# A change to a kernel

A Trainium2 kernel in Tile. Each change is traced through the code before it is run; then its result is given, and at the end why.

## The inputs

From the reference program:

~~~python
D_MODEL = 1024
BATCH = 1
SEQ = 1024
DEPTH = 1
MEM_LEN = 256
HEAD_DIM = 64
Q_BLOCK = 128
EPS = 1e-6
SB_HEADS = 8
SB_WIDTH = SB_HEADS * HEAD_DIM
DIL_CONFIG = ((128, 1), (512, 4), (2048, 16))
N_DIL_GROUPS = 3
DIL_HEADS_PER_GROUP = 4
DIL_HEADS = N_DIL_GROUPS * DIL_HEADS_PER_GROUP
DIL_WIDTH = DIL_HEADS * HEAD_DIM
DIL_OUT_WIDTH = DIL_HEADS_PER_GROUP * HEAD_DIM
DIL_STREAM_KEYS = 128
ALIBI_MAX_BIAS = 8.0
MEM_HEADS = 4
MEM_HEAD_DIM = 128
MEM_WIDTH = MEM_HEADS * MEM_HEAD_DIM
N_BRANCHES = 3
IN_WIDTH = 3 * SB_WIDTH + 3 * DIL_WIDTH + MEM_WIDTH
IN_SPLITS = (SB_WIDTH, 2 * SB_WIDTH, 3 * SB_WIDTH,
             3 * SB_WIDTH + DIL_WIDTH, 3 * SB_WIDTH + 2 * DIL_WIDTH, 3 * SB_WIDTH + 3 * DIL_WIDTH)
PEER_HEADS = 8
PEER_KEYS = 128
PEER_EXPERTS = PEER_KEYS * PEER_KEYS
PEER_TOPK = 16
PEER_QDIM = 256
PEER_HALF = PEER_QDIM // 2
PEER_CHUNK = 128
kernel_name = 'hybrid_sb_dilated_mem_peer_block'
_drawn_inputs = setup_inputs
def setup_inputs(seed: int = 0) -> dict:
    key = jax.random.key(seed)
    ks = jax.random.split(key, 24)
    D = D_MODEL
    def nrm(k, shape, scale):
        return jax.random.normal(k, shape, jnp.float32) * scale
    def gain(k, n):
        return 1.0 + 0.02 * jax.random.normal(k, (DEPTH, n), jnp.float32)
    return {
        'x': nrm(ks[0], (BATCH, SEQ, D), 1.0),
        'mem': nrm(ks[1], (BATCH, MEM_LEN, D), 1.0),
        'g_mix': gain(ks[2], D),
        'g_mem': gain(ks[3], D),
        'w_in': nrm(ks[4], (DEPTH, D, IN_WIDTH), D ** -0.5),
        'w_mem_kv': nrm(ks[5], (DEPTH, D, 2 * MEM_WIDTH), D ** -0.5),
        'g_q_dil': gain(ks[6], HEAD_DIM),
        'g_k_dil': gain(ks[7], HEAD_DIM),
        'g_q_mem': gain(ks[8], MEM_HEAD_DIM),
        'g_k_mem': gain(ks[9], MEM_HEAD_DIM),
        'w_o_sb': nrm(ks[10], (DEPTH, SB_WIDTH, D), SB_WIDTH ** -0.5),
        'w_o_dil': nrm(ks[11], (DEPTH, DIL_OUT_WIDTH, D), DIL_OUT_WIDTH ** -0.5),
        'w_o_mem': nrm(ks[12], (DEPTH, MEM_WIDTH, D), MEM_WIDTH ** -0.5),
        'w_gate': nrm(ks[13], (DEPTH, D, N_BRANCHES * D), D ** -0.5),
        'b_gate': nrm(ks[14], (DEPTH, N_BRANCHES * D), 0.02),
        'w_out': nrm(ks[15], (DEPTH, D, D), D ** -0.5),
        'g_ffn': gain(ks[16], D),
        'w_peer_q': nrm(ks[17], (DEPTH, D, PEER_HEADS * PEER_QDIM), D ** -0.5),
        'peer_subkeys': nrm(ks[18], (DEPTH, PEER_HEADS, 2, PEER_KEYS, PEER_HALF), PEER_HALF ** -0.5),
        'peer_u': nrm(ks[19], (DEPTH, PEER_EXPERTS, D), D ** -0.5),
        'peer_v': nrm(ks[20], (DEPTH, PEER_EXPERTS, D), (PEER_HEADS * PEER_TOPK) ** -0.5),
    }
def setup_inputs(seed=0):
    import zlib
    import numpy as np
    out = dict(_drawn_inputs(seed))
    spreads = {}
    factors = {'g_mix': 5.316,
     'g_mem': 8.0,
     'g_q_dil': 8.0,
     'g_k_dil': 8.0,
     'g_q_mem': 8.0,
     'g_k_mem': 8.0,
     'b_gate': 8.0,
     'g_ffn': 42.388}
    for name, (base, spread) in spreads.items():
        noise = np.random.default_rng([zlib.crc32(name.encode()), seed]).standard_normal(out[name].shape)
        drawn = base * np.exp(spread * noise) if base else spread * noise
        out[name] = __import__('jax').numpy.asarray(drawn.astype(out[name].dtype))
    for name, factor in factors.items():
        out[name] = (out[name] * factor).astype(out[name].dtype)
    return out
~~~

## The kernel

This version passes the check below. Parts that the changes do not touch are left out, as marked.

~~~python
from contextlib import ExitStack
import concourse.bass as bass
import concourse.tile as tile
from concourse import mybir
from concourse._compat import with_exitstack
F32 = mybir.dt.float32
BF = mybir.dt.bfloat16
I32 = mybir.dt.int32
U32 = mybir.dt.uint32
AF = mybir.ActivationFunctionType
OP = mybir.AluOpType
AX = mybir.AxisListType.X
PSUM = bass.MemoryType.PSUM
DRAM = bass.MemoryType.DRAM
D = 1024
T = 1024
NT = T // 128
KD = D // 128
MEM = 256
EPS = 1e-6
HUGE = 1e30
SLOPES = [2.0 ** (-8.0 * (i + 1) / 12.0) for i in range(12)]
DIL = ((1, 1), (4, 4), (16, 7))
NB_SB = 12
F32R = mybir.dt.float32r
MANUAL = dict(engines={mybir.EngineType.Activation})
GROUPS = (2, 2, 2, 2)
DENSE = (3, 4, 5)
ND = len(DENSE)
GATES = 3
PAUSE = 4
RG = 3
LAG = 1
RATE = (3500,) * 8
SPLIT = (0,)
AHEAD = 2
GMAX = max(GROUPS)
NMAX = GMAX * 128
QB = 8
SETS = {AF.Exp: "natural_log_exp_and_others", AF.Ln: "natural_log_exp_and_others",
        AF.Gelu: "gelu_and_others", AF.Tanh: "gelu_and_others"}
class Pipe:
    def __init__(self):
        self.items = []
    def tick(self):
        for it in list(self.items):
            f = it.pop(0)
            if f is not None:
                f()
            if not it:
                self.items.remove(it)
    def push(self, *parts):
        self.items.append(list(parts))
    def flush(self):
        while self.items:
            self.tick()
@with_exitstack
def block_kernel(ctx: ExitStack, tc: tile.TileContext, io):
    nc = tc.nc
    pool = lambda name, bufs, **kw: ctx.enter_context(tc.tile_pool(name=name, bufs=bufs, **kw))
    gat = pool("gat", 12)
    gw = pool("gw", 2)
    keep = pool("keep", 4)
    tk = pool("tk", 1)
    ps = pool("ps", 4, space=PSUM)
    pg = pool("pg", 1, space=PSUM)
    dram = pool("dram", 1, space=DRAM)
    ctx.enter_context(tc.manual_schedule(**MANUAL))
    onehot = keep.tile([96, 32], BF, bufs=1)
    iota = keep.tile([128, 128], F32, bufs=1)
    front = ctx.enter_context(ExitStack())
    pool = lambda name, bufs: front.enter_context(tc.tile_pool(name=name, bufs=bufs))
    const = pool("const", 1)
    wp = pool("wp", 5)
    big = pool("big", 5)
    act = pool("act", 1)
    kvp = pool("kvp", 1)
    tmp = pool("tmp", 2)
    small = pool("small", 2)
    gm = pool("gm", 4)
    TD = ND * 128
    cost = [0.0]
    table = [None]
    def bank():
        return ps.tile([128, 512], F32, name="bank")
    def mm(out, lhsT, rhs, **kw):
        n = 1
        for d in rhs.shape[1:]:
            n *= d
        cost[0] += 4 * (n / 2.4 + 2.5) * out.shape[0] / 128
        nc.tensor.matmul(out, lhsT, rhs, **kw)
    def flip(out, in_):
        cost[0] += 120
        nc.tensor.transpose(out, in_, ident)
    def actf(out, in_, f, **kw):
        s = SETS.get(f)
        if s and table[0] != s:
            nc.scalar.preload_act_table_set(s)
            table[0] = s
        nc.scalar.activation(out, in_, f, **kw)
    nc.gpsimd.iota(iota, pattern=[[1, 128]], base=0, channel_multiplier=0,
                   allow_small_or_imprecise_dtypes=True)
    dmat = const.tile([128, 128], F32)
    nc.gpsimd.iota(dmat, pattern=[[1, 4], [4, 32]], base=0, channel_multiplier=0,
                   allow_small_or_imprecise_dtypes=True)
    rows = keep.tile([128, 4], F32, bufs=1)
    rint = keep.tile([128, 2], I32, bufs=1)
    nc.gpsimd.iota(rint[:, 0:1], pattern=[[0, 1]], base=0, channel_multiplier=1)
    nc.vector.tensor_scalar(rint[:, 1:2], rint[:, 0:1], 31, None, op0=OP.bitwise_and)
    nc.vector.tensor_scalar(rint[:, 0:1], rint[:, 0:1], 5, None, op0=OP.logical_shift_right)
    nc.vector.tensor_copy(rows[:, 0:2], rint)
    nc.vector.tensor_scalar(rows[:, 1:2], rows[:, 1:2], 4.0, None, op0=OP.mult)
    nc.vector.tensor_add(rows[:, 2:3], rows[:, 0:1], rows[:, 1:2])
    nc.vector.tensor_scalar(dmat, dmat, rows[:, 2:3], None, op0=OP.subtract)
    ident = keep.tile([128, 128], F32, bufs=1)
    nc.vector.tensor_scalar(ident, dmat, 0.0, None, op0=OP.is_equal)
    diagneg = const.tile([128, 128], F32)
    nc.vector.tensor_scalar(diagneg, dmat, 0.0, -HUGE, op0=OP.is_le, op1=OP.mult)
    ntri = const.tile([128, 128], F32)
    nc.vector.tensor_scalar(ntri, dmat, 0.0, -1.0, op0=OP.is_le, op1=OP.mult)
    eps = const.tile([128, 1], F32)
    nc.vector.memset(eps, EPS)
    none = const.tile([128, 1], F32)
    nc.vector.memset(none, -1.0)
    nones = none.to_broadcast([128, 128])
    ones = const.tile([128, 128], F32)
    nc.vector.memset(ones, 1.0)
    ones64 = const.tile([128, 128], F32)
# ... lines 129 to 131 left out
    pj = tmp.tile([96, 32], I32, name="onm")
    nc.gpsimd.iota(pj, pattern=[[-1, 32]], base=0, channel_multiplier=1)
    nc.vector.tensor_scalar(pj, pj, 31, None, op0=OP.bitwise_and)
    nc.vector.tensor_scalar(onehot, pj, 0.0, None, op0=OP.is_equal)
    gofs, gwid, gnum, o = [], [], [], 0
    for dil, nb in DIL:
        gofs.append(o)
        gwid.append(128 if dil == 1 else 32)
        gnum.append(nb + 1 if dil == 1 else min(NT, nb + GMAX))
        o += gnum[-1] * gwid[-1]
    EW = max(o, 2 * NMAX, 2 * MEM)
    gaps = const.tile([128, o], F32)
    def gap_tables():
        d32 = tmp.tile([128, 32], F32, name="on")
        nc.vector.tensor_scalar(d32, iota[:, :32], 4.0, rows[:, 1:2], op0=OP.mult, op1=OP.subtract)
        for (dil, nb), o, w, num in zip(DIL, gofs, gwid, gnum):
            diff = dmat if dil == 1 else d32
            for bd in range(num):
                c = o + (num - 1 - bd) * w
                t = gaps[:, c:c + w]
                bad = tmp.tile([128, 128], F32, name="on")[:, :w]
                b2 = tmp.tile([128, 128], F32, name="onm")[:, :w]
# ... lines 154 to 157 left out
                if dil > 4:
                    gi = small.tile([128, 32], I32, name="gi")
# ... lines 160 to 164 left out
    vecs = const.tile([128, io["vecs"].shape[1]], F32)
    nc.scalar.dma_start(vecs, io["vecs"])
    g_mix, g_mem = vecs[:, 0:8], vecs[:, 8:16]
    b_gate = vecs[:, 16:40]
    gq_dil, gk_dil = vecs[:, 40:41], vecs[:, 41:42]
    gq_mem, gk_mem = vecs[:, 42:43], vecs[:, 43:44]
    hb = const.tile([128, 24], F32)
    nc.vector.tensor_scalar(hb, b_gate, 0.5, None, op0=OP.mult)
    gs = const.tile([128, 2], F32)
    nc.vector.tensor_scalar(gs[:, 0:1], gq_dil, 0.125, None, op0=OP.mult)
    nc.vector.tensor_scalar(gs[:, 1:2], gq_mem, 128.0 ** -0.5, None, op0=OP.mult)
    qpad = const.tile([128, 6, NMAX], F32)
    for i in range(6):
        h0 = 64 if i % 2 == 0 else 0
        nc.vector.memset(qpad[h0:h0 + 64, i, :], 0.0)
    c_sbk = dram.tile([4, 128, T], F32, name="c_sbk")
    c_sbv = dram.tile([4, 128, NT, 128], F32, name="c_sbv")
    c_dk = dram.tile([6, 128, T], F32, name="c_dk")
    c_dv = dram.tile([2, 128, NT, 128], F32, name="c_dv")
    c_dvc = dram.tile([4, T // 4, 4, 128], F32, name="c_dvc")
    c_mem = dram.tile([128, 2048], F32, name="c_mem")
    xres = dram.tile([NT, 128, D], F32, name="xres")
    b3d = dram.tile([NT, 4, 3, 32, D], BF, name="b3d")
    h2d = dram.tile([ND, 128, KD, 128], F32, name="h2d")
    seld = dram.tile([ND, 128, 3, 128], F32, name="seld")
    gd = dram.tile([TD // 32, 128, 128, 32], F32, name="gd")
    def load(out, src):
        nc.sync.dma_start(out, src)
    BR = ((0, 4), (4, 2), (6, 4))
    def weight_order(gidx):
        split = gidx in SPLIT
        every = slice(0, 8)
        if gidx == 0:
            for h in range(8):
                yield "w_kv", h, every, split and h < 4
        for p in range(4):
            for x in range(3):
                yield "w_in", 4 * x + p, every, split and x < 2
        for pp in range(2):
            for g in range(3):
                for x in range(3):
                    yield "w_in", NB_SB + 6 * x + 2 * g + pp, every, split and x < 2
            for h in range(2):
                yield "w_in", NB_SB + 18 + 2 * pp + h, every, split
        for n in range(8):
            for br, (k0, nk) in enumerate(BR):
                yield "w_gate", br * 8 + n, every, split
                yield "w_o", n, slice(k0, k0 + nk), False
        for c in range(8):
            yield "w_out", c, every, False
        for hp in range(16):
            yield "w_pq", hp, every, split
    def halves(hi, lo, src):
        actf(hi, src, AF.Copy)
        nc.vector.tensor_sub(lo, src, hi)
        return hi, lo
    def spare():
        return gat.tile([128, D], F32, name="uv").bitcast(F32R)
    class Weights:
        def __init__(self, gidx):
            self.order = weight_order(gidx)
            self.ready = []
            self.ahead = 1 if gidx == 0 else 2
        def prepare(self):
            e = next(self.order, None)
            if e is None:
                return
            key, i, ks, split = e
            w = wp.tile([128, 8, 128], F32, name="w")
            w = w[:, :ks.stop - ks.start]
            load(w, io[key][i][:, ks])
            if split:
                w = halves(*(spare().rearrange("p (k c) -> p k c", k=8) for _ in range(2)), w)
            self.ready.append((key, i, w))
        def __call__(self, key, i):
            while len(self.ready) <= self.ahead:
                n = len(self.ready)
                self.prepare()
                if len(self.ready) == n:
                    break
            k, j, w = self.ready.pop(0)
            assert (k, j) == (key, i), (k, j, key, i)
            return w
    def rstd_rows(ssq, n, dim):
        y = tmp.tile([128, NMAX], F32, name="rs")
        ms = tmp.tile([128, NMAX], F32, name="ms")
        nc.vector.tensor_scalar(ms[:, :n], ssq, 1.0 / dim, EPS, op0=OP.mult, op1=OP.add)
        actf(y[:, :n], ssq, AF.Ln, scale=1.0 / dim, bias=eps)
        actf(y[:, :n], y[:, :n], AF.Exp, scale=-0.5)
        a = tmp.tile([128, NMAX], F32, name="sq")
        actf(a[:, :n], y[:, :n], AF.Square)
        nc.vector.scalar_tensor_tensor(a[:, :n], a[:, :n], -0.5, ms[:, :n], op0=OP.mult, op1=OP.mult)
        nc.vector.scalar_tensor_tensor(y[:, :n], a[:, :n], 1.5, y[:, :n], op0=OP.add, op1=OP.mult)
        return y
    def norm_T(xT, n, gain, out):
        p = bank()
        for k in range(KD):
            sq = tmp.tile([128, NMAX], F32, name="sq")
            actf(sq[:, :n], xT[:, k, :n], AF.Square)
            mm(p[:, :n], ones, sq[:, :n], start=k == 0, stop=k == KD - 1)
        yield
        y = rstd_rows(p[:, :n], n, D)
        for k in range(KD):
            nc.vector.scalar_tensor_tensor(out[:, k, :n], xT[:, k, :n], gain[:, k:k + 1], y[:, :n],
                                           op0=OP.mult, op1=OP.mult)
        yield
    def proj_T(w, h, n):
        p = bank()
        if type(w) is tuple:
            wh, wl = w
            for k in range(KD):
                hh, hl = (x[:, k % 4, :n] for x in h[1][k // 4])
                mmr(p[:, :n], wh[:, k, :], hh, start=k == 0, stop=False)
                mmr(p[:, :n], wl[:, k, :], hh, start=False, stop=False)
                mmr(p[:, :n], wh[:, k, :], hl, start=False, stop=k == KD - 1)
            return p
        for k in range(KD):
            mm(p[:, :n], w[:, k, :], h[0][:, k, :n], start=k == 0, stop=k == KD - 1)
        return p
    def both(gidx, h, n):
        if gidx not in SPLIT:
            return h, None
        parts = []
        for k in range(0, KD, 4):
            parts.append(tuple(spare().rearrange("p (k n) -> p k n", k=4) for _ in range(2)))
            halves(*(x[:, :, :n] for x in parts[-1]), h[:, k:k + 4, :n])
        return h, parts
    def head_norm(p, n, dim, lhs, done):
        sq = tmp.tile([128, NMAX], F32, name="sq")
        actf(sq[:, :n], p[:, :n], AF.Square)
        def part():
            q = bank()
            mm(q[:, :n], lhs, sq[:, :n], start=True, stop=True)
            done(rstd_rows(q[:, :n], n, dim))
        return part
    def proj_v(w, hT, G, v, j0):
        p = bank()
        for i in range(G):
            for k in range(KD):
                mm(p[:, i * 128:(i + 1) * 128], hT[0][:, k, i * 128:(i + 1) * 128], w[:, k, :],
                   start=k == 0, stop=k == KD - 1)
        actf(v[:, j0:j0 + G, :], p[:, :G * 128].rearrange("p (g c) -> p g c", g=G), AF.Copy)
    def memory_kv(pipe, weights, mh):
        kv = big.tile([128, 2048], F32, name="big")
        kTm = kv[:, :1024].rearrange("p (h m) -> p h m", h=4)
        vm = kv[:, 1024:].rearrange("p (m c) -> p m c", m=2)
        for h in range(4):
            p = proj_T(weights("w_kv", h), mh, MEM)
            def done(y, p=p, h=h):
                nc.vector.scalar_tensor_tensor(kTm[:, h, :], p[:, :MEM], gk_mem, y[:, :MEM],
                                               op0=OP.mult, op1=OP.mult)
            part = head_norm(p, MEM, 128, ones, done)
            pipe.tick()
            pipe.push(part)
            yield
        for h in range(4):
# ... lines 321 to 324 left out
    def stick_breaking(pipe, weights, hT, n0, G, oT):
        N = G * 128
        t0 = n0 * 128
        nl = n0 + G - 1
        for p in range(4):
            kv = big.tile([128, 2048], F32, name="big")
            kT = kv[:, :1024]
            v = kv[:, 1024:].rearrange("p (t c) -> p t c", t=NT)
            if n0:
                load(kT[:, :t0], c_sbk[p, :, :t0])
# ... lines 335 to 346 left out
            proj_v(weights("w_in", 8 + p), hT, G, v, n0)
            if nl + 1 < NT:
                nc.scalar.dma_start(c_sbk[p, :, t0:t0 + N], kT[:, t0:t0 + N])
                nc.scalar.dma_start(c_sbv[p, :, n0:n0 + G], v[:, n0:n0 + G])
            pipe.tick()
            yield
            S = tmp.tile([128, 2, NMAX], F32, name="S", bufs=1)
            box = {}
            for b in range(nl, -1, -1):
                dg = b >= n0
                c0 = (b - n0) * 128 if dg else 0
                off = c0 + 128 if dg else 0
                z = bank().rearrange("p (s n) -> p s n", s=2)
                for s in range(2):
# ... lines 361 to 365 left out
                e = tmp.tile([128, EW], F32, name="e")[:, :2 * NMAX].rearrange("p (s n) -> p s n", s=2)
# ... lines 367 to 369 left out
                sp = tmp.tile([128, 2, NMAX], F32, name="sp")
# ... lines 371 to 385 left out
                def part2(b=b, c0=c0, e=e, p=p, v=v, box=box):
                    if b == nl:
                        box["o"] = bank()
                    for s in range(2):
                        mm(box["o"][64 * s:64 * s + 64, c0:N], v[:, b, 64 * s:64 * s + 64],
                           e[:, s, c0:N], start=b == nl, stop=b == 0, skip_group_check=True)
                    if b == 0:
                        nc.vector.tensor_copy(oT[:, p, :N], box["o"][:, :N])
# ... lines 394 to 396 left out
    def dilated(pipe, weights, hT, n0, G, oT, between):
        N = G * 128
        t0 = n0 * 128
        for pp in range(2):
            ks, vs, b0s = [], [], []
            for g, (dil, nb) in enumerate(DIL):
                pr = 2 * g + pp
                b0 = max(0, n0 - nb)
                cap = min(NT, nb + GMAX)
                pool_, name = (kvp, "k0") if g == 0 else (big, "big")
                kv = pool_.tile([128, cap * 128 if g == 0 else 2048], F32, name=name)
                k = kv[:, :cap * 128]
# ... lines 409 to 411 left out
                if g == 0:
                    v = kvp.tile([128, cap, 128], F32, name="v")
# ... lines 414 to 416 left out
                else:
                    v = kv[:, 1024:].rearrange("p (h c d) -> p h c d", h=2, c=4)
                    vn = tmp.tile([128, 2, NMAX], F32, name="sp").rearrange("p s n -> p (s n)")
                    vn = vn[:, :N].rearrange("p (g c) -> p g c", c=128)
                pq = proj_T(weights("w_in", NB_SB + pr), hT, N)
                def done_q(y, pq=pq, g=g):
                    for s in range(2):
                        r = slice(64 * s, 64 * s + 64)
                        nc.vector.scalar_tensor_tensor(qpad[r, 2 * g + s, :N], pq[r, :N], gs[r, 0:1],
                                                       y[r, :N], op0=OP.mult, op1=OP.mult)
                part = head_norm(pq, N, 64, ones64, done_q)
                pipe.tick()
                pipe.push(part)
                yield
                pk = proj_T(weights("w_in", NB_SB + 6 + pr), hT, N)
                def done_k(y, pk=pk, k=k, w0=w0, pr=pr):
                    nc.vector.scalar_tensor_tensor(k[:, w0:w0 + N], pk[:, :N], gk_dil, y[:, :N],
                                                   op0=OP.mult, op1=OP.mult)
                    if n0 + G < NT:
                        nc.scalar.dma_start(c_dk[pr, :, t0:t0 + N], k[:, w0:w0 + N])
                part = head_norm(pk, N, 64, ones64, done_k)
                pipe.tick()
                pipe.push(part)
                yield
                proj_v(weights("w_in", NB_SB + 12 + pr), hT, G, vn, 0)
                if g == 0:
                    if n0 + G < NT:
                        nc.scalar.dma_start(c_dv[pp, :, n0:n0 + G], vn)
                else:
                    dst = c_dvc[pr - 2, n0 * 32:(n0 + G) * 32].rearrange("(t a) c d -> c a t d", a=32)
                    for c in range(4):
# ... lines 448 to 462 left out
            for i in range(G):
                n = n0 + i
                on = tmp.tile([128, 128], F32, name="on")
                for s in range(2):
                    j = 2 * pp + s
                    P = tmp.tile([128, EW], F32, name="e")
# ... lines 469 to 497 left out
                    mx = small.tile([128, 4], F32, name="mx", bufs=3)
# ... lines 499 to 504 left out
                    def part0(P=P, chunks=chunks, full=full, sts=[]):
                        sts.clear()
                        for c in range(0, len(chunks), 4):
                            pt = bank()
                            part = chunks[c:c + 4]
                            for x, (_, _, m, pc) in enumerate(part):
                                flip(pt[:m, x * 128:(x + 1) * 128], P[:, pc:pc + m])
                            st = tmp.tile([128, 512], F32, name="pT")
                            f = max(0, min(4, full - c))
                            if f:
                                actf(st[:, :f * 128], pt[:, :f * 128], AF.Copy)
                            for x in range(f, len(part)):
                                m = part[x][2]
                                actf(st[:m, x * 128:(x + 1) * 128], pt[:m, x * 128:(x + 1) * 128], AF.Copy)
                            sts.append(st)
                    sts = part0.__defaults__[3]
                    def part1(chunks=chunks, sts=sts, mx=mx, s=s, on=on, vs=vs):
                        oo = bank()
                        last = len(chunks) - 1
                        for x, (g, ch, m, _) in enumerate(chunks):
                            st = sts[x // 4][:, x % 4 * 128:x % 4 * 128 + 128]
                            if g == 0:
                                mm(oo[:, :64], st, vs[0][:, ch, 64 * s:64 * s + 64], start=x == 0,
                                   stop=x == last, skip_group_check=True)
                            else:
                                for c in range(4):
                                    mm(oo[32 * c:32 * c + 32, :64], st[:m, 32 * c:32 * c + 32],
# ... lines 532 to 535 left out
                    def part2(on=on, i=i, pp=pp):
                        pt = bank()
                        flip(pt[:, :128], on)
                        actf(oT[:, 4 + pp, i * 128:(i + 1) * 128], pt[:, :128], AF.Copy)
                    pipe.tick()
                    pipe.push(part0, part1, *([part2] if s else []))
                    yield
    def memory_attn(pipe, weights, hT, n0, G, oT):
        N = G * 128
        kv = big.tile([128, 2048], F32, name="big")
# ... lines 546 to 548 left out
        for h in range(4):
            pq = proj_T(weights("w_in", NB_SB + 18 + h), hT, N)
            box = {}
            def done(y, pq=pq, box=box):
                q = box["q"] = tmp.tile([128, NMAX], F32, name="q")
                nc.vector.scalar_tensor_tensor(q[:, :N], pq[:, :N], gs[:, 1:2], y[:, :N],
                                               op0=OP.mult, op1=OP.mult)
            def scores(h=h, box=box):
                z = bank().rearrange("p (g m) -> p g m", g=2)
                for i in range(G):
                    mm(z[:, i, :], box["q"][:, i * 128:(i + 1) * 128], kTm[:, h, :], start=True, stop=True)
                mx = box["mx"] = small.tile([128, 8], F32, name="mxm")
                nc.vector.tensor_reduce(mx[:, 0:G], z[:, :G, :], AX, OP.max)
                nc.vector.tensor_scalar(mx[:, 2:2 + G], mx[:, 0:G], -1.0, None, op0=OP.mult)
                P = box["P"] = tmp.tile([128, 2, MEM], F32, name="S", bufs=1)
                for i in range(G):
                    actf(P[:, i, :], z[:, i, :], AF.Exp, bias=mx[:, 2 + i:3 + i],
                         accum_out=mx[:, 4 + i:5 + i])
                nc.vector.reciprocal(mx[:, 6:6 + G], mx[:, 4:4 + G])
            def mix(h=h, box=box):
                pt = bank()
                for i in range(G):
                    for m in range(2):
                        flip(pt[:, (2 * i + m) * 128:(2 * i + m + 1) * 128],
                             box["P"][:, i, m * 128:(m + 1) * 128])
                st = tmp.tile([128, 2, NMAX], F32, name="sp").rearrange("p s n -> p (s n)")
                actf(st[:, :G * 256], pt[:, :G * 256], AF.Copy)
                box["st"] = st
            def mix2(h=h, box=box):
                st = box["st"]
                o = bank()
                for i in range(G):
                    for m in range(2):
                        mm(o[:, i * 128:(i + 1) * 128], st[:, (2 * i + m) * 128:(2 * i + m + 1) * 128],
                           vm[:, m, h * 128:(h + 1) * 128], start=m == 0, stop=m == 1)
                box["on"] = on = tmp.tile([128, 2, 128], F32, name="onm")
                for i in range(G):
                    nc.vector.tensor_scalar(on[:, i, :], o[:, i * 128:(i + 1) * 128],
                                            box["mx"][:, 6 + i:7 + i], None, op0=OP.mult)
            def back(h=h, box=box):
                pt = bank()
                for i in range(G):
                    flip(pt[:, i * 128:(i + 1) * 128], box["on"][:, i, :])
                actf(oT[:, 6 + h, :N], pt[:, :N], AF.Copy)
            part = head_norm(pq, N, 128, ones, done)
            pipe.tick()
            pipe.push(part, scores, mix, mix2, back)
            yield
    def gating(pipe, weights, hT, N, oT, mT):
        for n in range(8):
            for br, (k0, nk) in enumerate(BR):
                p = proj_T(weights("w_gate", br * 8 + n), hT, N)
                t = tmp.tile([128, EW], F32, name="e")
# ... lines 602 to 608 left out
                if br == 0:
                    nc.vector.scalar_tensor_tensor(mT[:, n, :N], t[:, :N], 1.0, y[:, :N], op0=OP.add,
                                                   op1=OP.mult)
                else:
                    nc.vector.scalar_tensor_tensor(t[:, :N], t[:, :N], 1.0, y[:, :N], op0=OP.add,
                                                   op1=OP.mult)
                    nc.vector.tensor_add(mT[:, n, :N], mT[:, n, :N], t[:, :N])
                yield 1
    def out_proj(weights, mT, n0, G, x2):
        for i in range(G):
            load(x2[:, i, :], io["x"][n0 + i])
        for c in range(8):
            w = weights("w_out", c)
# ... lines 622 to 631 left out
    def ffn_norm(x2, n0, G, h2T):
        gffn = wp.tile([128, 8, 128], F32, name="w").rearrange("p a b -> p (a b)")
        load(gffn, bass.AP(tensor=io["g_ffn"].tensor, offset=io["g_ffn"].offset,
                                        ap=[[0, 128], [1, D]]))
        h2s = []
        for i in range(G):
            h2 = big.tile([128, D], F32, name="big")
            st = small.tile([128, 4], F32, name="st")
            actf(h2, x2[:, i, :], AF.Square, accum_out=st[:, 0:1])
            actf(st[:, 1:2], st[:, 0:1], AF.Ln, scale=1.0 / D, bias=eps)
            actf(st[:, 1:2], st[:, 1:2], AF.Exp, scale=-0.5)
# ... lines 643 to 645 left out
            nc.vector.scalar_tensor_tensor(st[:, 1:2], st[:, 3:4], 1.5, st[:, 1:2], op0=OP.add, op1=OP.mult)
            nc.vector.scalar_tensor_tensor(h2, x2[:, i, :], st[:, 1:2], gffn, op0=OP.mult, op1=OP.mult)
            nc.scalar.dma_start(xres[n0 + i], x2[:, i, :])
            h2s.append(h2)
            cost[0] += 1500
            yield
        for i, h2 in enumerate(h2s):
            for k in range(0, 8, 4):
                pt = bank()
                for j in range(4):
                    flip(pt[:, j * 128:(j + 1) * 128], h2[:, (k + j) * 128:(k + j + 1) * 128])
                actf(h2T[:, k:k + 4, i * 128:(i + 1) * 128], pt.rearrange("p (a b) -> p a b", a=4), AF.Copy)
            yield
        for i, h2 in enumerate(h2s):
            n = n0 + i
            if n in DENSE:
                nc.scalar.dma_start(h2d[DENSE.index(n)], h2T[:, :, i * 128:(i + 1) * 128])
            for part in range(3 if n not in DENSE else 0):
                b = gw.tile([128, D], BF, name="part", bufs=3)
                nc.vector.tensor_copy(b, h2)
                if part < 2:
                    nc.vector.tensor_sub(h2, h2, b)
                nc.scalar.dma_start(b3d[n, :, part], b)
                cost[0] += 1000
                yield
    def top16(vals, idx, data):
        nc.vector.max(vals[:, 0:8], data)
        nc.vector.max_index(idx[:, 0:8], vals[:, 0:8], data)
        nc.vector.match_replace(data, vals[:, 0:8], data, -3e38)
        nc.vector.max(vals[:, 8:16], data)
        nc.vector.max_index(idx[:, 8:16], vals[:, 8:16], data)
    def select(pipe, weights, h2T, n0, G, out):
        N = G * 128
        subk = big.tile([128, 16, 128], F32, name="big")
        load(subk, io["subk"])
        scs = [tk.tile([128, 16, 128], F32, name=f"sc{i}") for i in range(G)]
        for hp in range(16):
            p = proj_T(weights("w_pq", hp), h2T, N)
            q = tmp.tile([128, NMAX], F32, name="q")
            actf(q[:, :N], p[:, :N], AF.Copy)
            def part(hp=hp, q=q):
                z = bank()
                for i in range(G):
                    mm(z[:, i * 128:(i + 1) * 128], q[:, i * 128:(i + 1) * 128], subk[:, hp, :],
                       start=True, stop=True)
                for i in range(G):
                    actf(scs[i][:, hp, :], z[:, i * 128:(i + 1) * 128], AF.Copy)
            pipe.tick()
            pipe.push(part)
            yield
        pipe.flush()
        side.append(topk(n0, G, scs, out))
    def topk(n0, G, scs, out):
        for i in range(G):
            s16 = tk.tile([128, 8, 2, 16], F32, name="s16")
            i16 = tk.tile([128, 8, 2, 16], U32, name="i16")
# ... lines 702 to 706 left out
            f16 = tk.tile([128, 8, 2, 16], F32, name="f16")
# ... lines 708 to 714 left out
            ts = tk.tile([128, 8, 16], F32, name="ts")
            pos = tk.tile([128, 8, 16], U32, name="pos")
# ... lines 717 to 724 left out
            far = tk.tile([128, 8, 16], U32, name="far")
# ... lines 726 to 760 left out
            pt = bank()
            if n0 + i in DENSE:
                flip(pt[:, 0:128], sel[:, 0, :])
                flip(pt[:, 128:256], sel[:, 1, :])
                flip(pt[:, 256:384], flat(ge))
                st = room[:, :384].rearrange("p (a b) -> p a b", a=3)
                actf(st, pt[:, :384].rearrange("p (a b) -> p a b", a=3), AF.Copy)
                nc.scalar.dma_start(seld[DENSE.index(n0 + i)], st)
                stored.append(n0 + i)
                yield
                continue
            flip(pt[:, 0:128], idx)
            flip(pt[:, 128:256], flat(ge))
            iT = keep.tile([128, 128], I32, name="iT")
            nc.vector.tensor_copy(iT, pt[:, 0:128])
            gT = keep.tile([128, 128], F32, name="gT")
            nc.vector.tensor_copy(gT, pt[:, 128:256])
            out.append((n0 + i, iT, gT))
            yield
    def phase1(gidx, n0, G, out):
        N = G * 128
        pipe = Pipe()
        weights = Weights(gidx)
        xT = big.tile([128, 8, NMAX], F32, name="big")
        load(xT[:, :, :N], io["xT"][:, :, n0 * 128:n0 * 128 + N])
        hT = big.tile([128, 8, NMAX], F32, name="big")
        norm = norm_T(xT, N, g_mix, hT)
        if gidx == 0:
            memT = big.tile([128, 8, MEM], F32, name="big")
            load(memT, io["memT"])
            mh = big.tile([128, 8, MEM], F32, name="big")
            yield from norm_T(memT, MEM, g_mem, mh)
# ... lines 793 to 799 left out
            yield from kv
            weights.ahead = AHEAD
            gap_tables()
        else:
            yield from norm
            hT = both(gidx, hT, N)
        oT = act.tile([128, 10, NMAX], F32, name="oT")
# ... lines 807 to 810 left out
        mT = big.tile([128, 8, NMAX], F32, name="big")
        pipe.flush()
        yield from gating(pipe, weights, hT, N, oT, mT)
        x2 = big.tile([128, GMAX, D], F32, name="big")
        yield from out_proj(weights, mT, n0, G, x2)
        h2T = big.tile([128, 8, NMAX], F32, name="big")
        yield from ffn_norm(x2, n0, G, h2T)
        yield from select(pipe, weights, both(gidx, h2T, N), n0, G, out)
    def experts(n, iT, gT):
        po = pg.tile([128, D], F32, name="po")
        late = None
        def rows_of(c):
            b3 = gw.tile([96, D], BF, name="b3")
            nc.sync.dma_start(b3, b3d[n, c].rearrange("s t d -> (s t) d"))
            return b3
        for j in range(32):
            if j == 28:
                row = gw.tile([128, D], F32, name="row", bufs=1)
                for q in range(4):
                    nc.sync.dma_start(row[32 * q:32 * q + 32],
                                      xres[n].rearrange("(c q j) d -> q c j d", c=4, q=4)[q])
            c, jj = divmod(j, QB)
            if j == 0:
                b3n = rows_of(0)
                yield
            if jj == 0:
                b3 = b3n
            if jj == 4 and c < 3:
                b3n = rows_of(c + 1)
            acts = gw.tile([128, 4], F32, name="acts")
            parts = gw.tile([128, 2, 4], F32, name="parts")
            uvs = []
            for q in range(4):
                r = q * 8 + jj
                tok = 32 * c + r
                u, v = (gat.tile([128, D], F32, name="uv") for _ in range(2))
                uvs.append(v)
                for t, rows in ((u, io["u"]), (v, io["v"].rearrange("b p d -> (b p) d"))):
                    nc.gpsimd.indirect_dma_start(out=t, out_offset=None, in_=rows,
                                                 in_offset=bass.IndirectOffsetOnAxis(ap=iT[:, tok:tok + 1],
                                                                                     axis=0))
                for hh in range(2):
                    f = slice(hh * 512, (hh + 1) * 512)
                    pb = pg.tile([128, 512], F32, name="pb", bufs=2)
                    nc.tensor.matmul(pb, onehot[:, r:r + 1].to_broadcast([96, 128]), b3[:, f], start=True,
                                     stop=True)
                    nc.vector.scalar_tensor_tensor(u[:, f], u[:, f], 1.0, pb, op0=OP.mult, op1=OP.mult,
                                                   accum_out=parts[:, hh, q:q + 1])
                if late is not None and q == 0:
                    late()
                    late = None
                if q == 3:
                    nc.vector.tensor_add(acts, parts[:, 0], parts[:, 1])
                    ge = gw.tile([128, 4], F32, name="gel")
                    actf(ge, acts, AF.Gelu)
                    wz = gw.tile([128, 4, 32], F32, name="wz")
                    nc.vector.memset(wz, 0.0)
                    nc.vector.tensor_mul(wz[:, :, j], ge, gT.rearrange("p (c q j) -> p c q j", c=4, q=4)[:, c, :, jj])
                    def late(j=j, uvs=uvs, wz=wz):
                        for hh in range(2):
                            for q in range(4):
                                nc.tensor.matmul(po[32 * q:32 * q + 32, hh * 512:(hh + 1) * 512], wz[:, q, :],
                                                 uvs[q][:, hh * 512:(hh + 1) * 512], start=j == 0,
                                                 stop=j == 31, skip_group_check=True)
                yield
        late()
        nc.vector.tensor_add(row, row, po)
        nc.scalar.dma_start(io["out"][n], row)
    def mmr(out, lhsT, rhs, **kw):
        cost[0] += rhs.shape[-1] / 2.4 + 3
        nc.tensor.matmul(out, lhsT, rhs, **kw)
    def gate_matrix():
        late = None
        for i in range(ND):
            yield i
            sl = gm.tile([128, 3, 128], F32, name="sl", bufs=1)
            nc.sync.dma_start(sl, seld[i])
            yield i
            yield i
            for tb in range(4):
                sg = [big.tile([128, 64, 32], F32, name="big") for _ in range(2)]
                for t4 in range(0, 32, 2):
                    abs_ = []
                    for x in range(2):
                        t = tb * 32 + t4 + x
                        ab = gm.tile([128, 2, 128], F32, name="ab")
                        nc.vector.tensor_scalar(ab[:, 0, :], iota, sl[:, 0, t:t + 1], sl[:, 2, t:t + 1],
                                                op0=OP.is_equal, op1=OP.mult)
                        nc.vector.tensor_scalar(ab[:, 1, :], iota, sl[:, 1, t:t + 1], None,
                                                op0=OP.is_equal)
                        abs_.append(ab)
                    if late:
                        late()
                    def late(abs_=abs_, sg=sg, t4=t4, i=i, tb=tb):
                        p = bank()[:, :256]
                        for x, ab in enumerate(abs_):
                            mm(p[:, x * 128:(x + 1) * 128], ab[:, 1, :], ab[:, 0, :], start=True, stop=True)
                        pv = p.rearrange("p (t i) -> p t i", t=2)
                        for h in range(2):
                            actf(sg[h][:, :, t4:t4 + 2].rearrange("p i t -> p t i"),
                                 pv[:, :, h * 64:(h + 1) * 64], AF.Copy)
                        if t4 == 30:
                            for h in range(2):
                                nc.scalar.dma_start(gd[i * 4 + tb, :, h * 64:(h + 1) * 64, :], sg[h])
                    yield i
                late()
                late = None
                for _ in range(PAUSE):
                    yield i
        yield ND
    C = 2
    def dense():
        st = ctx.enter_context(ExitStack())
        dp = st.enter_context(tc.tile_pool(name="dp", bufs=2))
        hh = dp.tile([128, KD, TD], F32R, name="hh", bufs=1)
        hl = dp.tile([128, KD, TD], F32R, name="hl", bufs=1)
        acc = dp.tile([128, ND, D], F32, name="acc", bufs=1)
        for i in range(ND):
            r = dp.tile([128, KD, 128], F32, name="ur")
            load(r, h2d[i])
            c = slice(i * 128, (i + 1) * 128)
            actf(hh[:, :, c], r, AF.Copy)
            nc.vector.tensor_sub(hl[:, :, c], r, hh[:, :, c])
            load(acc[:, i, :], xres[DENSE[i]])
        yield
        def split(src, name, bufs):
            r = dp.tile([128, D], F32, name=name + "r")
            load(r, src)
            hi = dp.tile([128, D], F32R, name=name + "h", bufs=bufs)
            lo = dp.tile([128, D], F32R, name=name + "l", bufs=bufs)
            actf(hi, r, AF.Copy)
            nc.vector.tensor_sub(lo, r, hi)
            return hi, lo
        us, vs, ws = {}, {}, {}
        gt = {}
        us[0] = split(io["uT"][0], "u", 2)
        for c in range(128 // C):
            for x in range(C):
                e = c * C + x
                if e % 4 == 0:
                    gt = dp.tile([128, TD // 32, 4, 32], F32, name="g")
                    load(gt, gd[:, :, e:e + 4, :].rearrange("b p i t -> p b i t"))
                if e + 1 < 128:
                    us[e + 1] = split(io["uT"][e + 1], "u", 2)
                vs[x] = split(io["v"][e], "v", C)
                uh, ul = us.pop(e)
                a = bank()
                for k in range(KD):
                    kc = slice(k * 128, (k + 1) * 128)
                    mmr(a[:, :TD], uh[:, kc], hh[:, k, :], start=k == 0, stop=False)
                    mmr(a[:, :TD], ul[:, kc], hh[:, k, :], start=False, stop=False)
                    mmr(a[:, :TD], uh[:, kc], hl[:, k, :], start=False, stop=k == KD - 1)
                w = dp.tile([128, TD], F32, name="w")
# ... lines 964 to 966 left out
                wh = dp.tile([128, TD], F32R, name="wh", bufs=C)
                wl = dp.tile([128, TD], F32R, name="wl", bufs=C)
# ... lines 969 to 984 left out
        for i in range(ND):
            nc.sync.dma_start(io["out"][DENSE[i]], acc[:, i, :])
    ready, side, stored = [], [], []
    def sides(n):
        while n and side:
            if next(side[0], 0) == 0:
                side.pop(0)
            n -= 1
    gates = gate_matrix()
    def rest():
        n0 = built = 0
        for g in range(len(GROUPS)):
            for stage in phase1(g, n0, GROUPS[g], ready):
                if stage and built < ND:
                    want = sum(n < n0 for n in DENSE)
                    while len(stored) < want:
                        sides(1)
                    for _ in range(999 if stage == 2 else RG if g == GATES else 2):
                        if built < want:
                            built = next(gates)
# ... lines 1005 to 1009 left out
    def fill(nside):
        c = cost[0]
        if next(state["filler"], 0) == 0:
            state["filler"] = None
        state["spent"] += cost[0] - c + 50
        c = cost[0]
        sides(nside)
        cost[0] = c
# ... lines 1018 to 1030 left out
def kernel(**inputs):
# ... lines 1032 to 1036 left out
    def blocks(w):
        k, n = w.shape
        return w.reshape(k // 128, 128, n // 128, 128).transpose(2, 1, 0, 3)
# ... lines 1040 to 1064 left out
    io = {k: nc.dram_tensor("in_" + k, v.shape, F32, kind="ExternalInput").ap() for k, v in arrays.items()}
    io["out"] = nc.dram_tensor("out", (NT, 128, D), F32, kind="ExternalOutput").ap()
# ... lines 1067 to 1075 left out
~~~

## The check

Each version is built for the chip and then run in the instruction-level simulator with its race detector on. The run must end, and the outputs must be finite and agree with the reference within bounds. A version can fail by a data race, a semaphore race, a deadlock, NaN or inf, wrong values, a read of memory that it has not written, or a refusal by the build. The simulator fills memory that was never written with NaN and refuses most reads of bytes that still belong to an earlier tile. Tile gives a tile its slot at its first write; tiles of one tag take their slots in the order in which the code first writes them, while other ready work may be reordered; a deadlock over slots is found when the kernel is built.

## Change 1, to the kernel above

~~~diff
--- before.py
+++ after.py
@@ -31,6 +31,12 @@
 PAUSE = 4
 RG = 3
 LAG = 1
+LA = 2
+UB = 4
+VB = 7
+R4 = 2
+NBC = 2
+POOLQ = (0, 1, 2, 3)
 RATE = (3500,) * 8
 SPLIT = (0,)
 AHEAD = 2
@@ -58,7 +64,7 @@
 def block_kernel(ctx: ExitStack, tc: tile.TileContext, io):
     nc = tc.nc
     pool = lambda name, bufs, **kw: ctx.enter_context(tc.tile_pool(name=name, bufs=bufs, **kw))
-    gat = pool("gat", 12)
+    gat = pool("gat", 1)
     gw = pool("gw", 2)
     keep = pool("keep", 4)
     tk = pool("tk", 1)
@@ -71,7 +77,7 @@
     front = ctx.enter_context(ExitStack())
     pool = lambda name, bufs: front.enter_context(tc.tile_pool(name=name, bufs=bufs))
     const = pool("const", 1)
-    wp = pool("wp", 5)
+    wp = pool("wp", 4)
     big = pool("big", 5)
     act = pool("act", 1)
     kvp = pool("kvp", 1)
@@ -80,6 +86,7 @@
     gm = pool("gm", 4)
     TD = ND * 128
     cost = [0.0]
+    spares = [0]
     table = [None]
     def bank():
         return ps.tile([128, 512], F32, name="bank")
@@ -184,6 +191,7 @@
     c_dvc = dram.tile([4, T // 4, 4, 128], F32, name="c_dvc")
     c_mem = dram.tile([128, 2048], F32, name="c_mem")
     xres = dram.tile([NT, 128, D], F32, name="xres")
+    h2r = dram.tile([NT, 128, D], F32, name="h2r")
     b3d = dram.tile([NT, 4, 3, 32, D], BF, name="b3d")
     h2d = dram.tile([ND, 128, KD, 128], F32, name="h2d")
     seld = dram.tile([ND, 128, 3, 128], F32, name="seld")
@@ -219,7 +227,9 @@
         nc.vector.tensor_sub(lo, src, hi)
         return hi, lo
     def spare():
-        return gat.tile([128, D], F32, name="uv").bitcast(F32R)
+        spares[0] += 1
+        x = spares[0] % (UB + VB)
+        return gat.tile([128, D], F32, name="u" if x < UB else "v", bufs=UB if x < UB else VB).bitcast(F32R)
     class Weights:
         def __init__(self, gidx):
             self.order = weight_order(gidx)
@@ -660,7 +670,9 @@
             n = n0 + i
             if n in DENSE:
                 nc.scalar.dma_start(h2d[DENSE.index(n)], h2T[:, :, i * 128:(i + 1) * 128])
-            for part in range(3 if n not in DENSE else 0):
+            else:
+                nc.scalar.dma_start(h2r[n], h2)
+            for part in range(3 if n not in DENSE and len(POOLQ) < 4 else 0):
                 b = gw.tile([128, D], BF, name="part", bufs=3)
                 nc.vector.tensor_copy(b, h2)
                 if part < 2:
@@ -823,6 +835,20 @@
             b3 = gw.tile([96, D], BF, name="b3")
             nc.sync.dma_start(b3, b3d[n, c].rearrange("s t d -> (s t) d"))
             return b3
+        def rows4(j):
+            c, jj = divmod(j, QB)
+            t = gw.tile([128, D], F32, name="r4", bufs=R4)
+            nc.sync.dma_start(t[0:128:32], h2r[n].rearrange("(c q j) d -> c j q d", c=4, q=4)[c, jj])
+            return t
+        def gather(tok):
+            u = gat.tile([128, D], F32, name="u", bufs=UB)
+            v = gat.tile([128, D], F32, name="v", bufs=VB)
+            for t, rows in ((u, io["u"]), (v, io["v"].rearrange("b p d -> (b p) d"))):
+                nc.gpsimd.indirect_dma_start(out=t, out_offset=None, in_=rows,
+                                             in_offset=bass.IndirectOffsetOnAxis(ap=iT[:, tok:tok + 1], axis=0))
+            return u, v
+        order = [32 * c + 8 * q + jj for c in range(4) for jj in range(8) for q in range(4)]
+        ahead = []
         for j in range(32):
             if j == 28:
                 row = gw.tile([128, D], F32, name="row", bufs=1)
@@ -831,36 +857,47 @@
                                       xres[n].rearrange("(c q j) d -> q c j d", c=4, q=4)[q])
             c, jj = divmod(j, QB)
             if j == 0:
-                b3n = rows_of(0)
-                yield
-            if jj == 0:
-                b3 = b3n
-            if jj == 4 and c < 3:
-                b3n = rows_of(c + 1)
+                r4s = [rows4(0), rows4(1)]
+                if len(POOLQ) < 4:
+                    b3n = rows_of(0)
+                yield
+            if len(POOLQ) < 4:
+                if jj == 0:
+                    b3 = b3n
+                if jj == 4 and c < 3:
+                    b3n = rows_of(c + 1)
+            if j + 2 < 32:
+                r4s.append(rows4(j + 2))
+            r4 = r4s.pop(0)
             acts = gw.tile([128, 4], F32, name="acts")
             parts = gw.tile([128, 2, 4], F32, name="parts")
             uvs = []
             for q in range(4):
                 r = q * 8 + jj
                 tok = 32 * c + r
-                u, v = (gat.tile([128, D], F32, name="uv") for _ in range(2))
+                if late is not None:
+                    late()
+                    late = None
+                while len(ahead) <= LA and len(order):
+                    ahead.append(gather(order.pop(0)))
+                u, v = ahead.pop(0)
                 uvs.append(v)
-                for t, rows in ((u, io["u"]), (v, io["v"].rearrange("b p d -> (b p) d"))):
-                    nc.gpsimd.indirect_dma_start(out=t, out_offset=None, in_=rows,
-                                                 in_offset=bass.IndirectOffsetOnAxis(ap=iT[:, tok:tok + 1],
-                                                                                     axis=0))
-                for hh in range(2):
+                if q in POOLQ:
+                    bc = gw.tile([128, D], F32, name="bc", bufs=NBC)
+                    nc.gpsimd.partition_broadcast(bc, r4[32 * q:32 * q + 1])
+                    nc.vector.scalar_tensor_tensor(u, u, 1.0, bc, op0=OP.mult, op1=OP.mult,
+                                                   accum_out=acts[:, q:q + 1])
+                for hh in range(2 if q not in POOLQ else 0):
                     f = slice(hh * 512, (hh + 1) * 512)
                     pb = pg.tile([128, 512], F32, name="pb", bufs=2)
                     nc.tensor.matmul(pb, onehot[:, r:r + 1].to_broadcast([96, 128]), b3[:, f], start=True,
                                      stop=True)
                     nc.vector.scalar_tensor_tensor(u[:, f], u[:, f], 1.0, pb, op0=OP.mult, op1=OP.mult,
                                                    accum_out=parts[:, hh, q:q + 1])
-                if late is not None and q == 0:
-                    late()
-                    late = None
                 if q == 3:
-                    nc.vector.tensor_add(acts, parts[:, 0], parts[:, 1])
+                    for x in range(4):
+                        if x not in POOLQ:
+                            nc.vector.tensor_add(acts[:, x:x + 1], parts[:, 0, x:x + 1], parts[:, 1, x:x + 1])
                     ge = gw.tile([128, 4], F32, name="gel")
                     actf(ge, acts, AF.Gelu)
                     wz = gw.tile([128, 4, 32], F32, name="wz")
~~~

### Trace

**Step 1. Hunks in order.**
- Constants: LA=2, UB=4, VB=7, R4=2, NBC=2, POOLQ=(0,1,2,3).
- `gat` goes from 12 to 1 default buffers, and the tag "uv" is replaced by "u" (4) and "v" (7). `wp` goes from 5 to 4.
- `spares=[0]` is a new counter. `h2r` is a new DRAM tile [NT,128,D].
- `spare()` now picks tag "u" or "v" by `spares[0] % 11`.
- `ffn_norm` stores `h2` to `h2r[n]` for non-dense blocks; the `part` loop that fills `b3d` runs zero times.
- `experts` gains `rows4` (tag "r4", 2 buffers), `gather`, the lists `order` and `ahead`, `bc` (2 buffers), and `partition_broadcast` in place of the `pb` matmul. `late()` moves before the gathers.

**Step 2. Space.** `gat` goes from 48 to 44 KiB, `wp` drops 4 KiB, and `r4` and `bc` add 8 KiB each. The "b3" tiles (2 x 2 KiB) and "part" tiles (3 x 2 KiB) are no longer created. The net is about -2 KiB while the front pools, `wp` among them, are open.

**Step 3. Who writes `h2r`, and do the rows match?** `nc.scalar.dma_start(h2r[n], h2)` sits in the `else` of `if n in DENSE`, and `h2` holds `x2*rstd*gffn` by then. `b3d` is neither written nor read, since `rows_of` is guarded by `len(POOLQ) < 4`. `rows4(j)` takes `(c q j) d -> c j q d` at `[c, jj]`, which is row 32c+8q+jj for q = 0..3, put on partitions 0, 32, 64, 96. For j=9 (c=1, jj=1) and q=2 that is row 49, and `tok = 32*1 + 17 = 49`. The rows agree. The DMA steps partitions in dim 0 only, which the DMA rule permits.

**Step 4. Broadcast.** `partition_broadcast(bc, r4[32*q:32*q+1])` runs on GPSIMD from SBUF to SBUF, so the ban on PSUM does not apply. It reads only a row which `rows4` wrote. The Trainium skill does not say whether this instruction honours a start partition of 32q; a small doubt stays open.

**Step 5. Gather order and slots.** `order` lists 32c+8q+jj with c, jj, q nested, the same sequence as `tok`. At token k the gathers reach k+2.
- "u": at most 3 gathered tiles are live after the refill, plus the previous one, so 4 suffice.
- "v": at k=4j+3 the tiles 4j..4j+5 are live, which is 6 of 7, because `late()` of j-1 was emitted at q=0 before the gathers.
- The last trips: `order` is empty after 128 pops and `ahead` drains.

**Step 6. `r4` with two buffers.** At j=0, `rows4(0)`, `rows4(1)` and then `rows4(2)` are emitted before the broadcasts of row set 0, so three tiles share two slots. Is this a cycle? The write of `rows4(2)` waits for the release of `rows4(0)`, which follows four GPSIMD broadcasts. Those need `rows4(0)` and a free `bc`, and the `bc` readers need gathered `u`. None needs `rows4(2)`. It costs prefetch, but the dataflow contains no loop there.

**Step 7. `acts`.** With all q in POOLQ, each `accum_out=acts[:, q:q + 1]` writes one of the four columns before `actf(ge, acts, AF.Gelu)`. `parts` is allocated but never written or read, and the `tensor_add` loop is empty. The column set is complete.

**Step 8. `spare()` by hand.** The old code had one pool of 12 interchangeable slots. Now request s goes by s mod 11: s = 1, 2, 3 go to "u", s = 4..10 to "v", s = 11..14 to "u", and s = 15..21 to "v".

Group 0 has `SPLIT = (0,)`. In `weight_order`, `w_kv` h=0..3 are split, so `proj_T` takes its tuple branch and reads `h[1][k // 4]`. The memory operand therefore has to come as `both(...)` gives it: 4 spares. Lines 793 to 799, where that happens, are left out; the printed use requires it. `Weights.prepare` is reached in the printed code only from `__call__`, inside `memory_kv`, which already has `mh` as an argument.

Trips with `mh` taking s=1..4 (u, u, u, v), and `ahead = 1`:
- Call h=0 prepares weights 0 and 1: s=5..8, all "v". "v" holds 5.
- Call h=1 prepares weight 2: s=9, 10, "v". "v" holds 7 of 7 at most.
- Call h=2 prepares weight 3: s=11 and s=12, both "u". The `mh` parts hold three of four "u" slots; s=11 takes the fourth; s=12 needs a fifth.

**Step 9. Can that fifth slot come free?** The three `mh` tiles are read by `mmr(p[:, :n], wh[:, k, :], hh, ...)` and its companions for every split weight, up to h=3. Their release thus waits for the matmuls of weight 3. Those matmuls read `wl`, which is the s=12 tile, written by `nc.vector.tensor_sub(lo, src, hi)`, and that write is what waits for the slot. The tile s=11 is held by the same matmuls. This is a true dataflow cycle; no reordering of other ready work breaks it.

**Step 10. Does the unseen order rescue it?** Try `hT` split right after `mh`: `hT` takes s=5..8 in "v", weight 0 takes s=9, 10, and weight 1 takes s=11, 12 in "u". With three `mh` parts held that is again five. Try `hT` first: it holds s=1..3 in "u", `mh` takes s=5..8, weight 0 takes s=9, 10, and weight 1 takes s=11, 12, five again; `hT` stays until gating, which needs `oT` from memory attention, which needs the keys of weight 1. Splitting `hT` after call h=2 leaves the trips of step 8 unchanged. An unseen `prepare` ahead of `both` would shift the count.

**Step 11. Weighing.** The expert loop looks consistent; its open doubt is the broadcast's start partition, where a wrongly read row would show only at run time. The spare rotation comes earlier, during the build: two fixed tags cannot hold three long-lived "u" tiles and a pair that must coexist with them. A deadlock over slots is found when the kernel is built, so the forecast is that the build stops on a cycle over tag "u".

Verdict before the run: it deadlocks (chance of passing: 8 in 100).

### Result

The version deadlocked.

~~~text
DeadlockException: Deadlock detected!
Tile wz_5168 (needed by I-5169, InstMemset from kernel.py::904) is waiting for a slot of tag 'wz' (without tag= or offset=, a tile's tag is its name) of pool 'gw' (bufs=2); all of that tag's slots are held by wz_4820, wz_5021.
Tile u_349 (needed by I-351, InstTensorTensor from kernel.py::227) is waiting for a slot of tag 'u' (without tag= or offset=, a tile's tag is its name) of pool 'gat' (bufs=4); all of that tag's slots are held by u_211, u_212, u_215, u_348.
Tile w_512 (needed by I-513, InstDMACopy from kernel.py::200) is waiting for a slot of tag 'w' (without tag= or offset=, a tile's tag is its name) of pool 'wp' (bufs=4); all of that tag's slots are held by w_346, w_440, w_472, w_492.
If the tiles on a line above must be live at the same time, raise bufs= for their tag or give some of them another tag.
  line 1104, in kernel: with tile.TileContext(nc) as tc:
~~~

## Trying a fix

Steps 8 and 9 found this fault: u_349 is request s=12, u_348 is s=11, and u_211, u_212, u_215 are the memory parts. The wz_5168 and w_512 lines follow from the stall. Spares and gathers need one shared tag of UB + VB slots.

~~~diff
--- before.py
+++ after.py
@@ -87,5 +87,4 @@
     TD = ND * 128
     cost = [0.0]
-    spares = [0]
     table = [None]
     def bank():
@@ -228,7 +227,5 @@
         return hi, lo
     def spare():
-        spares[0] += 1
-        x = spares[0] % (UB + VB)
-        return gat.tile([128, D], F32, name="u" if x < UB else "v", bufs=UB if x < UB else VB).bitcast(F32R)
+        return gat.tile([128, D], F32, name="uv", bufs=UB + VB).bitcast(F32R)
     class Weights:
         def __init__(self, gidx):
@@ -842,6 +839,5 @@
             return t
         def gather(tok):
-            u = gat.tile([128, D], F32, name="u", bufs=UB)
-            v = gat.tile([128, D], F32, name="v", bufs=VB)
+            u, v = (gat.tile([128, D], F32, name="uv", bufs=UB + VB) for _ in range(2))
             for t, rows in ((u, io["u"]), (v, io["v"].rearrange("b p d -> (b p) d"))):
                 nc.gpsimd.indirect_dma_start(out=t, out_offset=None, in_=rows,
~~~

Memory parts (4), hT parts (4) and one weight pair (2) make 10 of 11 slots, so each pair can reach its matmuls and come free. In the expert loop at most six v and three u tiles must coexist, 9 of 11. Space stays at 44 KiB. The likely remaining risks are partition_broadcast from partition 32q, r4 with two slots, and the left-out order around hT; the first could still give wrong values. Chance of passing: 66 in 100.

The patched version passed the check.

The pass confirms that one shared tag cures the deadlock for the check; the patched version was not run on a chip. It gives up the separate depths of "u" and "v": UB and VB now count only as a sum. The try's "need" is too strong, since one shared tag is not the only possible cure: the message also names more buffers for the tag or another tag for some of the tiles. That u_211, u_212 and u_215 are the memory parts, and the count of 10 with hT, rest on left-out lines, so both are likely rather than shown. That the other two lines of the message follow from the stall fits the pass.

## Why change 1 failed

The rule that decides is slots per tag: a request waits for a slot of its own tag, though another tag of the pool may have one free. It comes from the message, which lists holders tag by tag. Before the change one tag "uv" with 12 buffers served operand parts, weight halves and gathered rows alike, and no counter dealt them out.

On a chip. The build stops while the instructions are being ordered, so no program exists and nothing reaches a chip.

The trace in hindsight. Steps 8 and 9 decided it, and the message and the patched version's pass bear them out. That `mh` is split before `memory_kv` rested on left-out lines. Step 10 tried other orders of the `hT` split; the message does not name the order. For the check, the pass settles step 4's doubt over the start partition in `partition_broadcast` and the two `r4` slots of step 6, since the patch leaves those lines alone. Step 5 has separate counts for "u" and "v"; the patched version merges the two tags.

To carry over. When a change divides one slot tag into several, follow which tag each request gets and add up, per tag, the long-lived tiles together with the short-lived ones that must be live beside them.
